# A change to a kernel

A Trainium2 kernel in raw Bass for eight cores. Each change is traced through the code before it is run; then its result is given, and at the end why.

## The inputs

From the reference program:

~~~python
D_MODEL = 1024
BATCH = 1
SEQ = 2048
DEPTH = 1
CHUNK = 64
HEAD_DIM = 64
ROPE_THETA = 10000.0
EPS = 1e-6
NEG_INF = -1e30
SWA_Q_HEADS = 8
SWA_KV_HEADS = 2
SWA_GROUP = SWA_Q_HEADS // SWA_KV_HEADS
SWA_WINDOW = 128
SWA_WINDOW_CHUNKS = SWA_WINDOW // CHUNK
SWA_Q_W = SWA_Q_HEADS * HEAD_DIM
SWA_KV_W = SWA_KV_HEADS * HEAD_DIM
SGU_GROUPS = 4
SGU_GROUP_WIDTH = 64
SGU_WIDTH = SGU_GROUPS * SGU_GROUP_WIDTH
SGU_BLOCK = 128
MEM_LEN = 256
MEM_HEADS = 4
MEM_WIDTH = MEM_HEADS * HEAD_DIM
N_BRANCHES = 3
D_FF = 4 * D_MODEL
IN_COLS = SWA_Q_W + 2 * SWA_KV_W + 2 * SGU_WIDTH + MEM_WIDTH
MIX_WIDTH = SWA_Q_W + SGU_WIDTH + MEM_WIDTH
IN_SPLITS = (SWA_Q_W, SWA_Q_W + SWA_KV_W, SWA_Q_W + 2 * SWA_KV_W,
             SWA_Q_W + 2 * SWA_KV_W + 2 * SGU_WIDTH)
kernel_name = 'hybrid_chunk_causal_gated_block'
_drawn_inputs = setup_inputs
def setup_inputs(seed: int = 0) -> dict:
    key = jax.random.key(seed)
    ks = jax.random.split(key, 24)
    f32 = jnp.float32
    nrm = lambda k, shp, scale: jax.random.normal(k, shp, f32) * scale
    gain = lambda k, shp: 1.0 + 0.02 * jax.random.normal(k, shp, f32)
    x = jax.random.normal(ks[0], (BATCH, SEQ, D_MODEL), f32)
    mem = jax.random.normal(ks[1], (BATCH, MEM_LEN, D_MODEL), f32)
    offset = jax.random.randint(ks[2], (BATCH,), 0, 65536, dtype=jnp.int32)
    positions = (offset[:, None] + jnp.arange(SEQ, dtype=jnp.int32)[None, :]).astype(jnp.int32)
    w_branch = jnp.concatenate([
        nrm(ks[13], (DEPTH, SWA_Q_W, D_MODEL), SWA_Q_W ** -0.5),
        nrm(ks[14], (DEPTH, SGU_WIDTH, D_MODEL), SGU_WIDTH ** -0.5),
        nrm(ks[15], (DEPTH, MEM_WIDTH, D_MODEL), MEM_WIDTH ** -0.5)], axis=1)
    return {
        'x': x,
        'mem': mem,
        'positions': positions,
        'attn_norm_g': gain(ks[3], (DEPTH, D_MODEL)),
        'w_in': nrm(ks[4], (DEPTH, D_MODEL, IN_COLS), D_MODEL ** -0.5),
        'swa_sinks': nrm(ks[5], (DEPTH, SWA_Q_HEADS), 1.0),
        'sgu_ln_g': gain(ks[6], (DEPTH, SGU_WIDTH)),
        'sgu_ln_b': nrm(ks[7], (DEPTH, SGU_WIDTH), 0.02),
        'sgu_w_s': nrm(ks[8], (DEPTH, SGU_GROUPS, SGU_BLOCK, SGU_BLOCK), SGU_BLOCK ** -0.5),
        'sgu_b_s': 1.0 + nrm(ks[9], (DEPTH, SGU_GROUPS, SGU_BLOCK), 0.1),
        'mem_norm_g': gain(ks[10], (DEPTH, D_MODEL)),
        'w_mem_kv': nrm(ks[11], (DEPTH, D_MODEL, 2 * MEM_WIDTH), D_MODEL ** -0.5),
        'w_gate': nrm(ks[12], (DEPTH, D_MODEL, N_BRANCHES * D_MODEL), D_MODEL ** -0.5),
        'b_gate': nrm(ks[16], (DEPTH, N_BRANCHES * D_MODEL), 0.02),
        'w_branch': w_branch,
        'w_out': nrm(ks[17], (DEPTH, D_MODEL, D_MODEL), D_MODEL ** -0.5),
        'ffn_norm_g': gain(ks[18], (DEPTH, D_MODEL)),
        'w_ff1': nrm(ks[19], (DEPTH, D_MODEL, D_FF), D_MODEL ** -0.5),
        'w_ff2': nrm(ks[20], (DEPTH, D_FF, D_MODEL), D_FF ** -0.5),
        'final_norm_g': gain(ks[21], (D_MODEL,)),
    }
def setup_inputs(seed=0):
    import zlib
    import numpy as np
    out = dict(_drawn_inputs(seed))
    spreads = {}
    factors = {'attn_norm_g': 4.737,
     'swa_sinks': 64.0,
     'sgu_ln_g': 22.508,
     'sgu_ln_b': 21.743,
     'mem_norm_g': 8.0,
     'b_gate': 8.0,
     'ffn_norm_g': 12.668,
     'final_norm_g': 7.593,
     'sgu_b_s': 3.725}
    for name, (base, spread) in spreads.items():
        noise = np.random.default_rng([zlib.crc32(name.encode()), seed]).standard_normal(out[name].shape)
        drawn = base * np.exp(spread * noise) if base else spread * noise
        out[name] = __import__('jax').numpy.asarray(drawn.astype(out[name].dtype))
    for name, factor in factors.items():
        out[name] = (out[name] * factor).astype(out[name].dtype)
    return out
~~~

## The kernel

This version passes the check below. Parts that the changes do not touch are left out, as marked.

~~~python
import concourse.bass as bass
from concourse import mybir
from contextlib import ExitStack
F32 = mybir.dt.float32
F32R = mybir.dt.float32r
I32 = mybir.dt.int32
ACT = mybir.ActivationFunctionType
ALU = mybir.AluOpType
AX = mybir.AxisListType
CORES = 8
P = 128
D = 1024
KC = D // P
SEQ = 2048
T = SEQ // CORES
CH = 64
HALO = CH
TH = HALO + T
NCH = T // CH
NT = T // P
MEM = 256
MT = MEM // P
EPS = 1e-6
SCALE = CH ** -0.5
GELU_C, GELU_S = 0.044715, 0.7978845608028654
MASKED = -1e31
WINDOWS = (0, HALO, TH - P)
FIRST, TOGETHER = 4, 4
PAIR = 2 * TH + 2 * TOGETHER * P
ATTEND = 0
Q_S, V_S, U_S, Z_S, QM_S = 4, 5, 6, 8, 10
PROJ, MEM_STRIPS, GATES, BRANCH, OUT, QUARTERS = 12, 4, 24, 8, 8, 4
# ... lines 33 to 37 left out
STRIPS = FF0 + QUARTERS * 2 * KC
HALVED = FIRST
RAW_SLOTS, W_SLOTS = 4, 4
WARM = 8
LO_AHEAD = W_SLOTS - 1
C_GATTN, C_GMEM, C_GFFN, C_GFIN = 0, 8, 16, 24
C_BGATE = 32
C_SINK = 56
C_INVF, C_SIGN, C_HALFPI, C_MASK = 60, 61, 62, 63
GAINS = 64
C_BS = GAINS
C_LNG = C_BS + 2 * P
C_LNB = C_LNG + 256
C_WS = C_LNB + 256
C_ALL = C_WS + 4 * P
ST_MAX, ST_NEGM, ST_SINKEXP, ST_SUM, ST_RDEN = 0, 4, 8, 12, 16
ST_BN, ST_LN, ST_LNRSTD = 20, 32, 36
ST_MS, ST_RSTD, ST_MEM_MS, ST_MEM_RSTD, ST_Y_MS, ST_Y_RSTD = 40, 44, 48, 50, 52, 54
ST_X1_SUM, ST_R2, ST_Y_SUM = 56, 58, 60
ST_QSCALE = 48 + 16
TWO_PI_PARTS = (6.28125, 0.00193023681640625, 5.062669515609741e-06, 7.6936233e-09)
ROUND = 12582912.0
def build(nc, xw, memT, early, weights, small, gfin, yT):
    ctx = ExitStack()
    with ctx:
        def sb(name, shape, dt=F32):
            return ctx.enter_context(nc.sbuf_tensor(name, shape, dt))
        def sem(name):
            return ctx.enter_context(nc.semaphore(name))
# ... lines 67 to 69 left out
        RAW = [sb(f"RAW{j}", [P, D]) for j in range(RAW_SLOTS)]
        W_hi = [sb(f"W_hi{j}", [P, D], F32R) for j in range(W_SLOTS)]
        W_lo = [sb(f"W_lo{j}", [P, D], F32R) for j in range(W_SLOTS)]
        XW = sb("XW", [P, GAINS + FIRST * PAIR])
        mem_x = sb("mem_x", [P, KC * MEM])
        G = sb("G", [P, GATES * T])
        C = sb("C", [P, C_ALL - GAINS])
        HB = sb("HB", [P, GATES])
        EARLY = sb("EARLY", [P, TH + P], I32)
# ... lines 79 to 85 left out
        KM, VM = sb("KM", [P, 2 * MEM]), sb("VM", [P, MT * 256])
        v_tok = sb("v_tok", [P, NCH * P])
        probsT, ff_rows = sb("probsT", [P, 1024]), sb("ff_rows", [P, 4 * T])
        st = sb("st", [P, 66])
        neg_sink = sb("neg_sink", [P, 4])
        mh, one = sb("mh", [P, 1]), sb("one", [P, 1])
        PS = ctx.enter_context(nc.psum_tensor("PS", [P, 8 * 512], F32))
        def bank(i, n=512, o=0):
            return PS[:, 512 * i + o:512 * i + o + n]
# ... lines 95 to 106 left out
        x2 = G[:, KC * T:2 * KC * T].rearrange("p (t c) -> p t c", t=NT)
        x1_tok = G[:, 2 * KC * T:3 * KC * T].rearrange("p (t c) -> p t c", t=NT)
        gain_row = mem_x[:, 0:D]
# ... lines 110 to 117 left out
        y_stored = [sem(f"y_stored{j}") for j in range(4)]
        gain_loaded = sem("gain_loaded")
        early_loaded, rest_loaded = (sem(n) for n in ("early_loaded", "rest_loaded"))
        names = """half_hi half_lo w_hi w_lo strip_done act_evicted dve_evicted setup hb_ready power_set warm_set
            x_hi h_ready x_squared x_sum x_stat x_ms x_rstd x_rows_ready x_spread x_rstd_ready
            mem_hi mem_ready mem_squared mem_sum mem_stat mem_ms mem_rstd mem_rows_ready mem_spread mem_rstd_ready
            angle_step angle trig rope_scaled q_scaled k_swapped k_step k_ready q_swapped q_step q_ready
            v_turned v_copied z_step z_y_ready z_tanh z_ready
            ln_stat ln_var ln_step ln_rstd ln_x ln_gx ln_ready sgu_mixed sgu_bias sgu_o sgu_hi sgu_ready
            scored masked row_max neg_max shifted exp_done den_done rden_done p_ready turned probsT_copied pv_done o_hi o_ready
            gate_ready term_ready merged_sum merged_hi merged_ready
            x1_ready hf_hi hf_ready x1_turned x1_copied x1_sum x1_ms r2_ready
            ff1_evicted hid_hi hid_sq hid_ready first_done x2_ready x2_sum x2_sums x2g_ready
            x2_ms y_rstd y_ready""".split()
        sig = {n: sem(n) for n in names}
        def place(h):
            return 2 * (h % 2) + h // 2
        def acc(half, t):
            return bank(4 + 2 * half + t)
        ff1_strip = lambda q, j: FF0 + q * 2 * KC + j
        ff2_strip = lambda q, m: FF0 + q * 2 * KC + KC + m
        hidden = lambda q: (M_hi, M_lo) if q % 2 == 0 else (O_hi, O_lo)
        def dve_evictions(s):
            return s - V_S + 1 - (MEM0 - QM_S if s >= MEM0 else 0)
        program = ctx.enter_context(nc.Block())
        @program.sync
        def _(sp):
            def load(s):
                if s >= FIRST + RAW_SLOTS:
                    sp.wait_ge(sig["w_lo"], s - RAW_SLOTS - FIRST + 1)
                sp.dma_start(RAW[s % RAW_SLOTS][:], weights[s - FIRST, :, :]).then_inc(raw_loaded[s % RAW_SLOTS], 16)
            half = KC * MEM // 2
            for j in range(FIRST):
                part = slice(GAINS + j * PAIR if j else 0, GAINS + (j + 1) * PAIR)
                sp.dma_start(XW[:, part], xw[:, part]).then_inc(first_loaded[j], 16)
            load(4)
            load(5)
            sp.dma_start(EARLY[:], early[:, :]).then_inc(early_loaded, 16)
            for s in range(6, 8):
                load(s)
            for j in range(2):
                part = slice(j * half, (j + 1) * half)
                sp.dma_start(mem_x[:, part], memT[:, part]).then_inc(mem_loaded[j], 16)
                load(8 + j)
            sp.dma_start(C[:], small[:, :]).then_inc(rest_loaded, 16)
            for s in range(10, FF0 + 4):
                load(s)
            sp.wait_ge(sig["turned"], NCH + NT)
            sp.dma_start(gain_row, gfin[0:1, :].partition_broadcast(P).squeeze(1)).then_inc(gain_loaded, 16)
            for s in range(FF0 + 4, STRIPS):
                load(s)
            for j in range(4):
                half, t = j % 2, j // 2
                sp.wait_ge(sig["y_ready"], j + 1)
                sp.dma_start(yT[:, 512 * j:512 * (j + 1)], x2[:, t, 512 * half:512 * (half + 1)]).then_inc(y_stored[j], 16)
            for j in range(4):
                sp.wait_ge(y_stored[j], 16)
        @program.tensor
        def _(pe):
            def product(s, k, out, hi, lo, start, stop, shared=False):
                w = slice(k * P, (k + 1) * P)
                wh, wl = W_hi[s % W_SLOTS][:, w], W_lo[s % W_SLOTS][:, w]
                pe.matmul(out, wh, hi, start=start, stop=False, skip_group_check=shared)
                pe.matmul(out, wh, lo, start=False, stop=False, skip_group_check=shared)
                return pe.matmul(out, wl, hi, start=False, stop=stop, skip_group_check=shared)
            def strip(s, out, src, pitch, first, width):
                pe.wait_ge(sig["w_lo"], s - HALVED + 1)
                for k in range(KC):
                    t = slice(k * pitch + first, k * pitch + first + width)
                    last = product(s, k, out, src[0][:, t], src[1][:, t], k == 0, k == KC - 1)
                last.then_inc(sig["strip_done"], 1)
            def bank_free(s):
                if s <= U_S:
                    pe.wait_ge(sig["act_evicted"], {V_S: 2, U_S: 1}[s])
                    return
                last = s - 4 if s - 2 in (Z_S, Z_S + 1, MEM0, MEM0 + 1) else s - 2
                if QM_S <= last < MEM0:
                    pe.wait_ge(sig["act_evicted"], last - QM_S + 6)
                else:
                    pe.wait_ge(sig["dve_evicted"], dve_evictions(last))
            def by_token(s, half, out, src, pitch, first, ready=None):
                pe.wait_ge(sig["w_lo"], s - HALVED + 1)
                for i in range(KC // 2):
# ... lines 201 to 213 left out
            def turn(out, in_):
                return pe.transpose(out, in_, ident)
            def spread(rows, out, starts, name):
                for j, t in enumerate(starts):
                    last = turn(out[:, t:t + P], rows[:, j * P:(j + 1) * P])
                last.then_inc(name, 1)
            def token_stat(src, out, starts, name):
                for j, t in enumerate(starts):
                    last = pe.matmul(out[:, j:j + 1], src[:, t:t + P], one[:], start=True, stop=True)
                last.then_inc(name, 1)
            H, O, M = (H_hi, H_lo), (O_hi, O_lo), (M_hi, M_lo)
# ... lines 225 to 238 left out
            def proj(s):
                if s >= V_S:
                    bank_free(s)
                at, width = (0, TH) if s == V_S else (HALO, T)
                strip(s, bank(4 if s == Q_S else s % 2, width), H, TH, at, width)
# ... lines 244 to 289 left out
            def swa_turn(n):
                pe.wait_ge(sig["p_ready"], (n + 1))
                for c in range(4):
                    last = turn(bank(4)[:, c * P:(c + 1) * P], probs[n % 2][:, c * P:(c + 1) * P])
                last.then_inc(sig["turned"], 1)
            def swa_pv(n):
                pe.wait_ge(sig["probsT_copied"], n + 1)
                if n == 0:
                    pe.wait_ge(sig["v_copied"], 1)
                pe.wait_ge(sig["o_ready"], n)
                for kv in range(2):
                    last = pe.matmul(bank(7)[CH * kv:CH * kv + CH, 0:256], v_tok[:, n * P + CH * kv:n * P + CH * kv + CH],
                                     probsT[:, 256 * kv:256 * kv + 256], start=True, stop=True)
                last.then_inc(sig["pv_done"], 1)
# ... lines 304 to 322 left out
            def mem_turn(t):
                pe.wait_ge(sig["p_ready"], (NCH + t + 1))
                for j in range(4 * MT):
                    last = turn(PS[:, 2048 + j * P:2048 + (j + 1) * P], probs[t % 2][:, j * P:(j + 1) * P])
                last.then_inc(sig["turned"], 1)
# ... lines 328 to 376 left out
            def strip_pair(s, outs, src, ready, late):
                for first, end in ((0, KC - late), (KC - late, KC)):
                    for j in range(2):
# ... lines 380 to 386 left out
                        if end == KC:
                            last.then_inc(sig["strip_done"], 1)
            pe.wait_ge(sig["dve_evicted"], dve_evictions(GATE0 + GATES - 1))
            strip_pair(OUT0, (bank(0, T), bank(1, T)), M, sig["merged_ready"], 2)
# ... lines 391 to 393 left out
            def ff1_bank(i):
                return bank((i + 2) % 3, T)
            def ff1(q):
                for j in range(KC):
                    i = q * KC + j
                    if i == 0:
                        pe.wait_ge(sig["x1_ready"], OUT - 1)
                        strip_pair(FF0, (ff1_bank(0), ff1_bank(1)), H, sig["hf_ready"], 1)
                    elif i >= 2:
                        if i == 2:
                            pe.wait_ge(sig["x1_ready"], OUT)
                        else:
                            pe.wait_ge(sig["ff1_evicted"], i - 2)
                        strip(ff1_strip(q, j), ff1_bank(i), H, T, 0, T)
                    if i == 3:
                        turn_x1()
            def turn_x1():
                for half in range(2):
                    for t in range(NT):
                        for j in range(4):
                            at = (4 * half + j) * T + t * P
                            last = turn(acc(half, t)[:, j * P:(j + 1) * P], x1[:, at:at + P])
                        last.then_inc(sig["x1_turned"], 1)
            def ff2(q):
                hi, lo = hidden(q)
                if q == 0:
                    pe.wait_ge(sig["x1_copied"], 4)
                for m in range(KC):
                    s, half, pair = ff2_strip(q, m), m // 4, m % 4
                    wh, wl = W_hi[s % W_SLOTS], W_lo[s % W_SLOTS]
                    pe.wait_ge(sig["w_lo"], s - HALVED + 1)
                    for t in range(NT):
                        for i in range(2):
                            k = 2 * pair + i
                            if half == 0 and t == 0:
                                pe.wait_ge(sig["hid_ready"], q * KC + k + 1)
                            tokens, cols = slice(k * T + t * P, k * T + (t + 1) * P), slice(512 * i, 512 * (i + 1))
                            begin, end = q == 0 and k == 0, q == QUARTERS - 1 and k == KC - 1
                            pe.matmul(acc(half, t), hi[:, tokens], wh[:, cols], start=begin, stop=False)
                            pe.matmul(acc(half, t), hi[:, tokens], wl[:, cols], start=False, stop=False)
                            last = pe.matmul(acc(half, t), lo[:, tokens], wh[:, cols], start=False, stop=end)
                        if t == 0 and q == QUARTERS - 1 and pair == 3:
                            last.then_inc(sig["first_done"], 1)
                    last.then_inc(sig["strip_done"], 1)
            for q in range(QUARTERS):
                ff1(q)
                ff2(q)
        @program.scalar
        def _(act):
            def split_hi(s):
                if s >= STRIPS:
                    return
                act.wait_ge(raw_loaded[s % RAW_SLOTS], 16 * (s // RAW_SLOTS))
                act.wait_ge(sig["strip_done"], s - W_SLOTS + 1)
                act.activation(W_hi[s % W_SLOTS][:], RAW[s % RAW_SLOTS][:], ACT.Copy).then_inc(sig["w_hi"], 1)
            def mean_square(src, c, n, name):
                act.activation(st[:, c:c + n], src, ACT.Copy, scale=1.0 / D, bias=EPS).then_inc(name, 1)
            def mem_hi(k):
                t = slice(k * MEM, (k + 1) * MEM)
                if k % 4 == 0:
                    act.wait_ge(mem_loaded[k // 4], 16)
                act.activation(M_hi[:, t], mem_x[:, t], ACT.Copy, scale=col(C_GMEM + k)).then_inc(sig["mem_hi"], 1)
            def x_hi(k):
                t = slice(k * TH, (k + 1) * TH)
                if k % 2 == 0:
                    act.wait_ge(first_loaded[k // 2], 16)
                act.activation(H_hi[:, t], x_at(k), ACT.Copy, scale=col(C_GATTN + k)).then_inc(sig["x_hi"], 1)
            def half_hi(k):
                j, part = k // 2, slice(k % 2 * TOGETHER * P, (k % 2 + 1) * TOGETHER * P)
                act.activation(W_hi[j][:, part], first_w(j)[:, part], ACT.Copy).then_inc(sig["half_hi"], 1)
            def evict(i):
                s = FIRST - 1 if i < TOGETHER else Q_S + i - TOGETHER
                act.wait_ge(sig["strip_done"], s + 1)
                dst = q_raw[:, i - 1, :] if i else k_raw[:]
                act.activation(dst, bank(i, T if i else TH), ACT.Copy).then_inc(sig["act_evicted"], 1)
            def evict_qm(j):
                act.wait_ge(sig["strip_done"], QM_S + j + 1)
                act.activation(qm[:, j * T:(j + 1) * T], bank((QM_S + j) % 2, T), ACT.Copy).then_inc(sig["act_evicted"], 1)
            def x_squares(j):
                t = slice(2 * j * TH, 2 * (j + 1) * TH)
                act.activation(x_sq[:, t], pairs[:, j, 0:2 * TH], ACT.Square).then_inc(sig["x_squared"], 1)
            def mem_squares(j):
                t = slice(2 * j * MEM, 2 * (j + 1) * MEM)
                if j % 2 == 0:
                    act.wait_ge(mem_loaded[j // 2], 16)
                act.activation(mem_sq[:, t], mem_x[:, t], ACT.Square).then_inc(sig["mem_squared"], 1)
# ... lines 480 to 532 left out
            def gelu_tanh():
                act.wait_ge(sig["z_y_ready"], 1)
                act.activation(z_y[:], z_y[:], ACT.Tanh, scale=GELU_S).then_inc(sig["z_tanh"], 1)
            def gate_slot(g):
                split_hi(GATE0 + g + W_SLOTS)
                act.wait_ge(sig["dve_evicted"], dve_evictions(GATE0 + g))
                act.activation(G3[:, g, :], gate_in[g % 2], ACT.Tanh, bias=HB[:, g:g + 1], scale=0.5)\
                    .then_inc(sig["gate_ready"], 1)
            def swa_exps(n):
                act.wait_ge(sig["neg_max"], n + 1)
                for c in range(4):
                    act.activation(probs[n % 2][:, c * P:(c + 1) * P], scores[:, c, 0:P], ACT.Exp, scale=SCALE,
                                   bias=st[:, ST_NEGM + c:ST_NEGM + c + 1],
                                   accum_out=st[:, ST_SUM + c:ST_SUM + c + 1]).then_inc(sig["exp_done"], 1)
                act.wait_ge(sig["shifted"], n + 1)
                act.activation(st[:, ST_SINKEXP:ST_SINKEXP + 4], st[:, ST_SINKEXP:ST_SINKEXP + 4], ACT.Exp)\
                    .then_inc(sig["exp_done"], 1)
            def mem_exps(t):
                act.wait_ge(sig["neg_max"], NCH + t + 1)
                for c in range(4):
                    act.activation(probs[t % 2][:, c * MEM:(c + 1) * MEM], scores[:, c, :], ACT.Exp,
                                   scale=st[:, ST_QSCALE + t:ST_QSCALE + t + 1],
                                   bias=st[:, ST_NEGM + c:ST_NEGM + c + 1],
                                   accum_out=st[:, ST_SUM + c:ST_SUM + c + 1]).then_inc(sig["exp_done"], 1)
            def turned_copy(i, width):
                act.wait_ge(sig["turned"], i + 1)
                act.activation(probsT[:, 0:width], PS[:, 2048:2048 + width], ACT.Copy).then_inc(sig["probsT_copied"], 1)
            def head_major(tile, k0, n, t0, width):
                return tile[:].rearrange("p (k t) -> p k t", t=T)[:, k0:k0 + n, t0:t0 + width]
            def swa_o(n):
                act.wait_ge(sig["pv_done"], n + 1)
                act.activation(head_major(O_hi, 0, 4, n * CH, CH), bank(7, 256).rearrange("p (s c) -> p s c", c=CH),
                               ACT.Copy).then_inc(sig["o_hi"], 1)
            def mem_o(t):
                act.wait_ge(sig["pv_done"], NCH + t + 1)
                act.activation(head_major(O_hi, 6, 2, t * P, P), bank(7, 256).rearrange("p (s c) -> p s c", c=P),
                               ACT.Copy).then_inc(sig["o_hi"], 1)
            def sgu_o():
                act.wait_ge(sig["sgu_o"], 1)
                act.activation(O_hi[:, 4 * T:6 * T].rearrange("p (j t) -> p j t", t=T), mixed, ACT.Copy).then_inc(sig["sgu_hi"], 1)
            def square_x2(half):
                for t in range(NT):
                    i, c = 2 * half + t, ST_Y_SUM + 2 * t + half
                    act.wait_ge(sig["x2_ready"], i + 1)
                    if half == 0:
                        act.wait_ge(sig["x1_sum"], NT)
                    else:
                        act.wait_ge(sig["x2_sum"], i - 1)
                    act.activation(ff_rows[:, 512 * t:512 * (t + 1)], x2[:, t, 512 * half:512 * (half + 1)], ACT.Square,
                                   accum_out=st[:, c:c + 1]).then_inc(sig["x2_sum"], 1)
            for g in range(GATES):
                if g == ATTEND:
                    swa_exps(0)
                gate_slot(g)
                for n in range(NCH):
                    if g == 3 * n + 2 + ATTEND:
# ... lines 589 to 608 left out
            for m in range(OUT):
                t = slice(m * T, (m + 1) * T)
                act.wait_ge(sig["x1_ready"], m + 1)
                act.activation(H_hi[:, t], x1[:, t], ACT.Copy, scale=col(C_GFFN + m)).then_inc(sig["hf_hi"], 1)
                split_hi(OUT0 + m + W_SLOTS)
            def ff1(q):
                hi = hidden(q)[0]
                for j in range(KC):
                    i = q * KC + j
                    act.wait_ge(sig["strip_done"], ff1_strip(q, j) + 1)
                    if i >= 2:
                        act.wait_ge(sig["hid_sq"], i - 1)
                    act.activation(relu[i % 2], bank((i + 2) % 3, T), ACT.Relu).then_inc(sig["ff1_evicted"], 1)
                    act.wait_ge(sig["ff1_evicted"], i + 1)
                    act.activation(hi[:, j * T:(j + 1) * T], relu[i % 2], ACT.Square).then_inc(sig["hid_hi"], 1)
                    split_hi(ff1_strip(q, j) + W_SLOTS)
                    if i in (4, 5):
                        for t in range(NT):
                            half = i - 4
                            act.wait_ge(sig["x1_turned"], 2 * half + t + 1)
                            act.activation(x1_tok[:, t, 512 * half:512 * (half + 1)], acc(half, t), ACT.Copy)\
                                .then_inc(sig["x1_copied"], 1)
                    if i in (6, 7):
                        t = i - 6
                        act.wait_ge(sig["x1_copied"], 4)
                        if t == 1:
                            act.wait_ge(sig["x1_sum"], 1)
                        act.activation(ff_rows[:], x1_tok[:, t, :], ACT.Square,
                                       accum_out=st[:, ST_X1_SUM + t:ST_X1_SUM + t + 1]).then_inc(sig["x1_sum"], 1)
            for q in range(QUARTERS):
                ff1(q)
                for m in range(KC):
                    split_hi(ff2_strip(q, m) + W_SLOTS)
                    if q == QUARTERS - 1 and m == 5:
                        square_x2(0)
            square_x2(1)
        @program.vector
        def _(dve):
            def split_lo(s):
                if s >= STRIPS:
                    return
                dve.wait_ge(sig["w_hi"], s - HALVED + 1)
                hi, lo, raw = W_hi[s % W_SLOTS], W_lo[s % W_SLOTS], RAW[s % RAW_SLOTS][:]
                dve.tensor_tensor(lo[:], raw, f32(hi[:]), ALU.subtract).then_inc(sig["w_lo"], 1)
            def rows_of(dst, c, n, ready, name):
                dve.wait_ge(ready, 1)
                dve.tensor_copy(dst[:, 0:n * P].rearrange("p (t c) -> p t c", c=P),
                                st[:, c:c + n].unsqueeze(2).to_broadcast([P, n, P])).then_inc(name, 1)
            def mem_low(k):
                t = slice(k * MEM, (k + 1) * MEM)
                dve.wait_ge(sig["mem_hi"], k + 1)
                dve.scalar_tensor_tensor(M_lo[:, t], mem_x[:, t], col(C_GMEM + k), f32(M_hi[:, t]), ALU.mult, ALU.subtract)\
                    .then_inc(sig["mem_ready"], 1)
            def x_low(k):
                t = slice(k * TH, (k + 1) * TH)
                dve.wait_ge(sig["x_hi"], k + 1)
                dve.scalar_tensor_tensor(H_lo[:, t], x_at(k), col(C_GATTN + k), f32(H_hi[:, t]), ALU.mult, ALU.subtract)\
                    .then_inc(sig["h_ready"], 1)
            def half_lo(k):
                j, part = k // 2, slice(k % 2 * TOGETHER * P, (k % 2 + 1) * TOGETHER * P)
                dve.wait_ge(sig["half_hi"], k + 1)
                dve.tensor_tensor(W_lo[j][:, part], first_w(j)[:, part], f32(W_hi[j][:, part]), ALU.subtract)\
                    .then_inc(sig["half_lo"], 1)
# ... lines 672 to 675 left out
            def fold(tile, width, i, squared, name):
                dve.wait_ge(squared, 4)
                n = width >> (i + 1)
                if i:
                    dve.wait_ge(name, i)
                dve.tensor_tensor(tile[:, 0:n], tile[:, 0:n], tile[:, n:2 * n], ALU.add).then_inc(name, 1)
# ... lines 682 to 687 left out
            def evict(s, dst, src, scale):
                dve.wait_ge(sig["strip_done"], s + 1)
                dve.tensor_tensor(dst, src, scale, ALU.mult).then_inc(sig["dve_evicted"], 1)
# ... lines 691 to 709 left out
            def scale_angles():
                dve.wait_ge(sig["trig"], 3)
                dve.tensor_tensor(SIN[:], SIN[:], x_rstd_bc[:], ALU.mult).then_inc(sig["rope_scaled"], 1)
                dve.tensor_tensor(COS[:], COS[:], x_rstd_bc[:], ALU.mult).then_inc(sig["rope_scaled"], 1)
            def turn_keys():
                dve.wait_ge(sig["k_swapped"], 4 * 16)
                dve.wait_ge(sig["rope_scaled"], 2)
                dve.tensor_tensor(k_rot[:], k_rot[:], SIN[:], ALU.mult).then_inc(sig["k_step"], 1)
                dve.tensor_tensor(k_raw[:], k_raw[:], COS[:], ALU.mult).then_inc(sig["k_step"], 1)
                dve.wait_ge(sig["k_step"], 2)
                dve.tensor_tensor(k_rot[:], k_rot[:], k_raw[:], ALU.add).then_inc(sig["k_ready"], 1)
# ... lines 721 to 730 left out
            def gelu_argument():
                dve.wait_ge(sig["dve_evicted"], QM_S - V_S)
                dve.scalar_tensor_tensor(z_y[:], z_raw[:], GELU_C, z_raw[:], ALU.mult, ALU.mult).then_inc(sig["z_step"], 1)
            def gelu_argument_rest():
                dve.wait_ge(sig["z_step"], 1)
                dve.scalar_tensor_tensor(z_y[:], z_y[:], 1.0, z_raw[:], ALU.add, ALU.mult).then_inc(sig["z_y_ready"], 1)
            def gelu_twice():
                dve.wait_ge(sig["z_tanh"], 1)
                dve.scalar_tensor_tensor(z_g[:], z_y[:], 1.0, z_raw[:], ALU.add, ALU.mult).then_inc(sig["z_ready"], 1)
# ... lines 740 to 747 left out
            def evict_tokens(s, dst, src, c):
                dve.wait_ge(sig["strip_done"], s + 2)
                for t in range(2):
                    cols = slice(256 * t, 256 * (t + 1))
                    dve.tensor_scalar(dst[:, cols], src[:, cols], st[:, c + t:c + t + 1], None, ALU.mult)\
                        .then_inc(sig["dve_evicted"], 1)
# ... lines 754 to 789 left out
            def gate_slot(g):
                if g >= 2:
                    dve.wait_ge(sig["gate_ready"], g - 1)
                evict(GATE0 + g, gate_in[g % 2], bank((GATE0 + g) % 2, T), own)
# ... lines 794 to 807 left out
            def mem_head(t):
                i = NCH + t
                dve.wait_ge(sig["scored"], i + 1)
                dve.tensor_reduce(st[:, ST_MAX:ST_MAX + 4], scores, AX.X, ALU.max).then_inc(sig["row_max"], 1)
                dve.wait_ge(sig["row_max"], i + 1)
                dve.wait_ge(sig["q_scaled"], 1)
                dve.tensor_scalar(st[:, ST_NEGM:ST_NEGM + 4], st[:, ST_MAX:ST_MAX + 4], st[:, ST_QSCALE + t:ST_QSCALE + t + 1],
                                  -1.0, ALU.mult, ALU.mult).then_inc(sig["neg_max"], 1)
            def normalise(i, width):
                p3 = probs[i % 2][:, 0:4 * width].rearrange("p (c k) -> p c k", k=width)
                dve.reciprocal(st[:, ST_RDEN:ST_RDEN + 4], st[:, ST_SUM:ST_SUM + 4]).then_inc(sig["rden_done"], 1)
                dve.wait_ge(sig["rden_done"], i + 1)
                dve.tensor_tensor(p3, p3, st[:, ST_RDEN:ST_RDEN + 4].unsqueeze(2).to_broadcast([P, 4, width]), ALU.mult)\
                    .then_inc(sig["p_ready"], 1)
            def swa_tail(n):
                dve.wait_ge(sig["exp_done"], 5 * (n + 1))
                dve.tensor_tensor(st[:, ST_SUM:ST_SUM + 4], st[:, ST_SUM:ST_SUM + 4],
                                  st[:, ST_SINKEXP:ST_SINKEXP + 4], ALU.add).then_inc(sig["den_done"], 1)
                dve.wait_ge(sig["den_done"], n + 1)
                normalise(n, P)
            def mem_tail(t):
                dve.wait_ge(sig["exp_done"], 5 * NCH + 4 * (t + 1))
                normalise(NCH + t, MEM)
            def low(k0, n, t0, width, i):
                view = lambda tile: tile[:].rearrange("p (k t) -> p k t", t=T)[:, k0:k0 + n, t0:t0 + width]
                dve.wait_ge(sig["o_hi"], i + 1)
                dve.tensor_tensor(view(O_lo), bank(7, 256).rearrange("p (s c) -> p s c", c=width), f32(view(O_hi)),
                                  ALU.subtract).then_inc(sig["o_ready"], 1)
            def layer_norm():
                dve.wait_ge(sig["z_ready"], 1)
                for t in range(NT):
                    bn, mv = slice(ST_BN + 6 * t, ST_BN + 6 * t + 6), slice(ST_LN + 2 * t, ST_LN + 2 * t + 2)
                    dve.bn_stats(st[:, bn], z_g[:, 256 * (NT + t):256 * (NT + t + 1)]).then_inc(sig["ln_stat"], 1)
                    dve.wait_ge(sig["ln_stat"], t + 1)
                    dve.bn_aggr(st[:, mv], st[:, bn]).then_inc(sig["ln_var"], 1)
# ... lines 843 to 862 left out
            def sgu_low():
                dve.wait_ge(sig["sgu_hi"], 1)
                dve.wait_ge(sig["sgu_o"], 1)
                own = lambda tile: tile[:, 4 * T:6 * T].rearrange("p (j t) -> p j t", t=T)
                dve.tensor_tensor(own(O_lo), mixed, f32(own(O_hi)), ALU.subtract)\
                    .then_inc(sig["sgu_ready"], 1)
# ... lines 869 to 914 left out
            def merged_low(m):
                t = slice(m * T, (m + 1) * T)
                dve.wait_ge(sig["merged_hi"], m + 1)
                dve.scalar_tensor_tensor(M_lo[:, t], term[m % 2][:, 0:T], 0.5, f32(M_hi[:, t]), ALU.mult, ALU.subtract)\
                    .then_inc(sig["merged_ready"], 1)
# ... lines 920 to 926 left out
            for m in range(OUT):
                t = slice(m * T, (m + 1) * T)
                dve.wait_ge(sig["strip_done"], OUT0 + m + 1)
                dve.tensor_tensor(x1[:, t], bank(m % 2, T), x_at(m, HALO), ALU.add).then_inc(sig["x1_ready"], 1)
                dve.wait_ge(sig["x1_ready"], m + 1)
                if m < OUT - 1:
# ... lines 933 to 938 left out
            def ff1(q):
                hi, lo = hidden(q)
                for j in range(KC):
                    i, t = q * KC + j, slice(j * T, (j + 1) * T)
                    dve.wait_ge(sig["ff1_evicted"], i + 1)
                    dve.tensor_tensor(hid[i % 2], relu[i % 2], relu[i % 2], ALU.mult).then_inc(sig["hid_sq"], 1)
                    dve.wait_ge(sig["hid_sq"], i + 1)
                    dve.wait_ge(sig["hid_hi"], i + 1)
                    dve.tensor_tensor(lo[:, t], hid[i % 2], f32(hi[:, t]), ALU.subtract).then_inc(sig["hid_ready"], 1)
                    split_lo(ff1_strip(q, j) + LO_AHEAD)
            def x2_of(half):
                for t in range(NT):
                    cols = slice(512 * half, 512 * (half + 1))
                    if t == 0:
                        dve.wait_ge(sig["first_done"], half + 1)
                    else:
                        dve.wait_ge(sig["strip_done"], ff2_strip(QUARTERS - 1, 4 * half + 3) + 1)
                    dve.scalar_tensor_tensor(x2[:, t, cols], acc(half, t), st[:, ST_R2 + t:ST_R2 + t + 1], x1_tok[:, t, cols],
                                             ALU.mult, ALU.add).then_inc(sig["x2_ready"], 1)
            for q in range(QUARTERS):
                ff1(q)
                if q == 0:
                    dve.wait_ge(sig["x1_sum"], NT)
                    dve.tensor_scalar(st[:, ST_R2:ST_R2 + NT], st[:, ST_X1_SUM:ST_X1_SUM + NT], 1.0 / D, EPS, ALU.mult, ALU.add)\
                        .then_inc(sig["x1_ms"], 1)
                    dve.wait_ge(sig["x1_ms"], 1)
                    dve.reciprocal(st[:, ST_R2:ST_R2 + NT], st[:, ST_R2:ST_R2 + NT]).then_inc(sig["r2_ready"], 1)
                for m in range(KC):
                    split_lo(ff2_strip(q, m) + LO_AHEAD)
                    if q == QUARTERS - 1 and m == 4:
                        dve.wait_ge(sig["r2_ready"], 1)
                        x2_of(0)
            x2_of(1)
            dve.wait_ge(gain_loaded, 16)
            for t in range(NT):
                dve.wait_ge(sig["x2_ready"], 3 + t)
                dve.wait_ge(sig["x2_sum"], 3 + t)
                dve.tensor_tensor(x2[:, t, :], x2[:, t, :], gain_row, ALU.mult).then_inc(sig["x2g_ready"], 1)
                if t == 0:
                    continue
                sums = st[:, ST_Y_SUM:ST_Y_SUM + 2 * NT].rearrange("p (t j) -> p t j", j=2)
                dve.tensor_tensor(st[:, ST_Y_MS:ST_Y_MS + NT], sums[:, :, 0], sums[:, :, 1], ALU.add).then_inc(sig["x2_sums"], 1)
            dve.wait_ge(sig["x2_sums"], 1)
            dve.tensor_scalar(st[:, ST_Y_MS:ST_Y_MS + NT], st[:, ST_Y_MS:ST_Y_MS + NT], 1.0 / D, EPS, ALU.mult, ALU.add)\
                .then_inc(sig["x2_ms"], 1)
            dve.wait_ge(sig["y_rstd"], 1)
            for j in range(4):
                half, t = j % 2, j // 2
                cols = slice(512 * half, 512 * (half + 1))
                dve.wait_ge(sig["x2g_ready"], t + 1)
                dve.tensor_scalar(x2[:, t, cols], x2[:, t, cols], st[:, ST_Y_RSTD + t:ST_Y_RSTD + t + 1], None, ALU.mult)\
                    .then_inc(sig["y_ready"], 1)
        @program.gpsimd
        def _(pool):
            def power(out, in_, width, name):
                return pool.tensor_tensor(out, in_, mh[:].to_broadcast([P, width]), ALU.pow).then_inc(name, 1)
            pool.memset(warm, 1.0).then_inc(sig["warm_set"], 1)
            pool.memset(mh[:], -0.5).then_inc(sig["power_set"], 1)
            pool.memset(one[:], 1.0).then_inc(sig["power_set"], 1)
            pool.wait_ge(sig["power_set"], 2)
            def swap_halves(dst, src, name):
                for j in range(4):
                    o = 32 * (j ^ 1)
                    pool.dma_start(dst[32 * j:32 * j + 32], src[o:o + 32]).then_inc(name, 16)
            pool.wait_ge(sig["act_evicted"], 1)
            swap_halves(k_rot, k_raw, sig["k_swapped"])
            pool.wait_ge(sig["x_ms"], 1)
            power(st[:, ST_RSTD:ST_RSTD + 3], st[:, ST_MS:ST_MS + 3], 3, sig["x_rstd"])
            pool.wait_ge(sig["act_evicted"], 5)
            swap_halves(q_rot, q_raw, sig["q_swapped"])
            pool.wait_ge(sig["mem_ms"], 1)
            power(st[:, ST_MEM_RSTD:ST_MEM_RSTD + MT], st[:, ST_MEM_MS:ST_MEM_MS + MT], MT, sig["mem_rstd"])
            for t in range(NT):
                c, v = ST_LNRSTD + t, ST_LN + 2 * t + 1
                pool.wait_ge(sig["ln_var"], t + 1)
                pool.tensor_scalar(st[:, c:c + 1], st[:, v:v + 1], 4.0 * EPS, None, ALU.add).then_inc(sig["ln_step"], 1)
                pool.wait_ge(sig["ln_step"], t + 1)
                power(st[:, c:c + 1], st[:, c:c + 1], 1, sig["ln_rstd"])
            for m in range(BRANCH):
                t3 = term[m % 2]
                pool.wait_ge(sig["term_ready"], m + 1)
                pool.tensor_tensor(t3[:, 0:T], t3[:, 0:T], t3[:, T:2 * T], ALU.add).then_inc(sig["merged_sum"], 1)
                pool.wait_ge(sig["merged_sum"], 2 * m + 1)
                pool.tensor_tensor(t3[:, 0:T], t3[:, 0:T], t3[:, 2 * T:3 * T], ALU.add).then_inc(sig["merged_sum"], 1)
            pool.wait_ge(sig["x2_ms"], 1)
            power(st[:, ST_Y_RSTD:ST_Y_RSTD + NT], st[:, ST_Y_MS:ST_Y_MS + NT], NT, sig["y_rstd"])
def layout(x, mem, positions, attn_norm_g, w_in, swa_sinks, sgu_ln_g, sgu_ln_b, sgu_w_s, sgu_b_s, mem_norm_g,
           w_mem_kv, w_gate, b_gate, w_branch, w_out, ffn_norm_g, w_ff1, w_ff2, final_norm_g):
    import numpy as np
    def feature_major(a):
        n = a.shape[0]
        return np.ascontiguousarray(a.reshape(n, KC, P).transpose(2, 1, 0)).reshape(P, KC * n)
    def strips(w):
        n = w.shape[1] // P
        return w.reshape(KC, P, n, P).transpose(2, 1, 0, 3).reshape(n, P, D)
    def blocks(w):
        return w.reshape(4, 2, P, 2, 512).transpose(3, 0, 2, 1, 4).reshape(8, P, D)
    def halves(w):
        return w.reshape(2, KC // 2, P, 256).transpose(0, 2, 1, 3).reshape(2, P, D)
    q_cols = np.concatenate([np.arange(CH) + CH * h for j in range(4) for h in (j, j + 4)])
    cols = np.concatenate([np.arange(512, 640), q_cols, np.arange(640, 1536)])
    rows = np.concatenate([q_cols, np.arange(512, D)])
    ff = []
    for q in range(QUARTERS):
        ff += [strips(w_ff1[0][:, q * D:(q + 1) * D]), blocks(w_ff2[0][q * D:(q + 1) * D])]
    w_in = w_in[0][:, cols]
    z, qm = 8 * P, 10 * P
    heads = strips(w_in[:, :z])
    first = heads[:TOGETHER].reshape(TOGETHER, P, FIRST, 2, P).transpose(2, 1, 3, 0, 4).reshape(FIRST, P, 2 * TOGETHER * P)
    weights = np.concatenate([heads[TOGETHER:], halves(w_in[:, z:qm]), strips(w_in[:, qm:]),
                              halves(w_mem_kv[0][:, 256:]), strips(w_mem_kv[0][:, :256]),
                              strips(w_gate[0]), strips(w_branch[0][rows]), strips(w_out[0])] + ff)
    chunked = lambda v: v.reshape(-1, P).T
    half = CH // 2
    freq = (10000.0 ** (-np.arange(half) / half)).astype(np.float32)
    sinks = np.repeat(swa_sinks[0].reshape(4, 2).T, CH, axis=0)
    b_s = np.repeat(sgu_b_s[0].reshape(2, 2, P).transpose(1, 0, 2).reshape(2, 2 * P), CH, axis=0)
    row = lambda v: np.broadcast_to(v.reshape(1, -1), (P, v.size))
    padded = np.concatenate([np.zeros((HALO, D), x.dtype), x[0]])
    positions = np.concatenate([np.zeros((1, HALO), positions.dtype), positions], axis=1)
    unit = np.eye(P, dtype=np.float32).view(np.int32)
    maps = []
    for c in range(CORES):
        fixed = np.zeros((P, 4), np.float32)
        fixed[:, 0] = np.tile(freq, 4)
        fixed[:, 1] = np.tile(np.repeat(np.array([-1, 1], np.float32), half), 2)
        fixed[:, 2] = np.pi / 2
        fixed[:, 3] = MASKED if c == 0 else 0.0
        small = np.concatenate([
            chunked(attn_norm_g[0]), chunked(mem_norm_g[0]), chunked(ffn_norm_g[0]), chunked(final_norm_g),
            chunked(b_gate[0]), sinks, fixed, b_s,
            row(sgu_ln_g[0]), row(sgu_ln_b[0]), sgu_w_s[0].transpose(2, 0, 1).reshape(P, 4 * P)], axis=1)
        gains, small = small[:, :GAINS], small[:, GAINS:]
        here = slice(c * T, c * T + TH)
        x_pairs = feature_major(padded[here]).reshape(P, FIRST, 2 * TH)
        xw = np.concatenate([gains, np.concatenate([x_pairs, first.transpose(1, 0, 2)], axis=2).reshape(P, FIRST * PAIR)], axis=1)
        maps.append({"xw": xw, "memT": feature_major(mem[0]),
                     "early": np.concatenate([np.broadcast_to(positions[:, here], (P, TH)), unit], axis=1), "weights": weights,
                     "small": np.ascontiguousarray(small), "gfin": np.ascontiguousarray(final_norm_g.reshape(1, D))})
    return maps
def kernel(**inputs):
# ... lines 1080 to 1084 left out
    aps = {n: nc.dram_tensor(n, a.shape, mybir.dt.from_np(a.dtype), kind="ExternalInput").ap() for n, a in maps[0].items()}
    yT = nc.dram_tensor("yT", (P, KC * T), F32, kind="ExternalOutput").ap()
    build(nc, yT=yT, **aps)
# ... lines 1088 to 1091 left out
~~~

## The check

Each version is built for the chip and then run in the instruction-level simulator with its race detector on. The run must end, and the outputs must be finite and agree with the reference within bounds. A version can fail by a data race, a semaphore race, a deadlock, NaN or inf, wrong values, a read of memory that it has not written, or a refusal by the build. The simulator fills memory that was never written with NaN and refuses most reads of bytes that still belong to an earlier tile.

## Change 1, to the kernel above

~~~diff
--- before.py
+++ after.py
@@ -127,7 +127,7 @@
             scored masked row_max neg_max shifted exp_done den_done rden_done p_ready turned probsT_copied pv_done o_hi o_ready
             gate_ready term_ready merged_sum merged_hi merged_ready
             x1_ready hf_hi hf_ready x1_turned x1_copied x1_sum x1_ms r2_ready
-            ff1_evicted hid_hi hid_sq hid_ready first_done x2_ready x2_sum x2_sums x2g_ready
+            ff1_evicted hid_hi hid_sq hid_ready first_done x2_ready x2_sum x2g_ready y_scaled
             x2_ms y_rstd y_ready""".split()
         sig = {n: sem(n) for n in names}
         def place(h):
@@ -139,6 +139,7 @@
         hidden = lambda q: (M_hi, M_lo) if q % 2 == 0 else (O_hi, O_lo)
         def dve_evictions(s):
             return s - V_S + 1 - (MEM0 - QM_S if s >= MEM0 else 0)
+        y_part = lambda j: x2[:, j // 2, 512 * (j % 2):512 * (j % 2 + 1)]
         program = ctx.enter_context(nc.Block())
         @program.sync
         def _(sp):
@@ -166,10 +167,9 @@
             sp.dma_start(gain_row, gfin[0:1, :].partition_broadcast(P).squeeze(1)).then_inc(gain_loaded, 16)
             for s in range(FF0 + 4, STRIPS):
                 load(s)
-            for j in range(4):
-                half, t = j % 2, j // 2
-                sp.wait_ge(sig["y_ready"], j + 1)
-                sp.dma_start(yT[:, 512 * j:512 * (j + 1)], x2[:, t, 512 * half:512 * (half + 1)]).then_inc(y_stored[j], 16)
+            for j in (0, 1, 3):
+                sp.wait_ge(sig["y_ready"], min(j, 2) + 1)
+                sp.dma_start(yT[:, 512 * j:512 * (j + 1)], y_part(j)).then_inc(y_stored[j], 16)
             for j in range(4):
                 sp.wait_ge(y_stored[j], 16)
         @program.tensor
@@ -418,23 +418,30 @@
                 hi, lo = hidden(q)
                 if q == 0:
                     pe.wait_ge(sig["x1_copied"], 4)
-                for m in range(KC):
+                def part(m, t):
                     s, half, pair = ff2_strip(q, m), m // 4, m % 4
                     wh, wl = W_hi[s % W_SLOTS], W_lo[s % W_SLOTS]
                     pe.wait_ge(sig["w_lo"], s - HALVED + 1)
+                    for i in range(2):
+                        k = 2 * pair + i
+                        if half == 0 and t == 0:
+                            pe.wait_ge(sig["hid_ready"], q * KC + k + 1)
+                        tokens, cols = slice(k * T + t * P, k * T + (t + 1) * P), slice(512 * i, 512 * (i + 1))
+                        begin, end = q == 0 and k == 0, q == QUARTERS - 1 and k == KC - 1
+                        pe.matmul(acc(half, t), hi[:, tokens], wh[:, cols], start=begin, stop=False)
+                        pe.matmul(acc(half, t), hi[:, tokens], wl[:, cols], start=False, stop=False)
+                        last = pe.matmul(acc(half, t), lo[:, tokens], wh[:, cols], start=False, stop=end)
+                    if t == 0 and q == QUARTERS - 1 and pair == 3:
+                        last.then_inc(sig["first_done"], 1)
+                    if t == 1:
+                        last.then_inc(sig["strip_done"], 1)
+                together = 4 if q == QUARTERS - 1 else KC
+                for m in range(together):
                     for t in range(NT):
-                        for i in range(2):
-                            k = 2 * pair + i
-                            if half == 0 and t == 0:
-                                pe.wait_ge(sig["hid_ready"], q * KC + k + 1)
-                            tokens, cols = slice(k * T + t * P, k * T + (t + 1) * P), slice(512 * i, 512 * (i + 1))
-                            begin, end = q == 0 and k == 0, q == QUARTERS - 1 and k == KC - 1
-                            pe.matmul(acc(half, t), hi[:, tokens], wh[:, cols], start=begin, stop=False)
-                            pe.matmul(acc(half, t), hi[:, tokens], wl[:, cols], start=False, stop=False)
-                            last = pe.matmul(acc(half, t), lo[:, tokens], wh[:, cols], start=False, stop=end)
-                        if t == 0 and q == QUARTERS - 1 and pair == 3:
-                            last.then_inc(sig["first_done"], 1)
-                    last.then_inc(sig["strip_done"], 1)
+                        part(m, t)
+                for t in range(NT):
+                    for m in range(together, KC):
+                        part(m, t)
             for q in range(QUARTERS):
                 ff1(q)
                 ff2(q)
@@ -579,7 +586,7 @@
                     else:
                         act.wait_ge(sig["x2_sum"], i - 1)
                     act.activation(ff_rows[:, 512 * t:512 * (t + 1)], x2[:, t, 512 * half:512 * (half + 1)], ACT.Square,
-                                   accum_out=st[:, c:c + 1]).then_inc(sig["x2_sum"], 1)
+                                   scale=1.0 / 32, accum_out=st[:, c:c + 1]).then_inc(sig["x2_sum"], 1)
             for g in range(GATES):
                 if g == ATTEND:
                     swa_exps(0)
@@ -642,6 +649,11 @@
                     if q == QUARTERS - 1 and m == 5:
                         square_x2(0)
             square_x2(1)
+            act.wait_ge(sig["x2g_ready"], 1)
+            act.wait_ge(sig["y_rstd"], 2)
+            act.activation(y_part(2), y_part(2), ACT.Copy, scale=st[:, ST_Y_RSTD + 1:ST_Y_RSTD + 2]).then_inc(sig["y_scaled"], 1)
+            act.wait_ge(sig["y_scaled"], 1)
+            act.dma_start(yT[:, 2 * 512:3 * 512], y_part(2)).then_inc(y_stored[2], 16)
         @program.vector
         def _(dve):
             def split_lo(s):
@@ -946,15 +958,14 @@
                     dve.wait_ge(sig["hid_hi"], i + 1)
                     dve.tensor_tensor(lo[:, t], hid[i % 2], f32(hi[:, t]), ALU.subtract).then_inc(sig["hid_ready"], 1)
                     split_lo(ff1_strip(q, j) + LO_AHEAD)
-            def x2_of(half):
-                for t in range(NT):
-                    cols = slice(512 * half, 512 * (half + 1))
-                    if t == 0:
-                        dve.wait_ge(sig["first_done"], half + 1)
-                    else:
-                        dve.wait_ge(sig["strip_done"], ff2_strip(QUARTERS - 1, 4 * half + 3) + 1)
-                    dve.scalar_tensor_tensor(x2[:, t, cols], acc(half, t), st[:, ST_R2 + t:ST_R2 + t + 1], x1_tok[:, t, cols],
-                                             ALU.mult, ALU.add).then_inc(sig["x2_ready"], 1)
+            def x2_of(half, t):
+                cols = slice(512 * half, 512 * (half + 1))
+                if t == 0:
+                    dve.wait_ge(sig["first_done"], half + 1)
+                else:
+                    dve.wait_ge(sig["strip_done"], ff2_strip(QUARTERS - 1, 4 * half + 3) + 1)
+                dve.scalar_tensor_tensor(x2[:, t, cols], acc(half, t), st[:, ST_R2 + t:ST_R2 + t + 1], x1_tok[:, t, cols],
+                                         ALU.mult, ALU.add).then_inc(sig["x2_ready"], 1)
             for q in range(QUARTERS):
                 ff1(q)
                 if q == 0:
@@ -967,27 +978,23 @@
                     split_lo(ff2_strip(q, m) + LO_AHEAD)
                     if q == QUARTERS - 1 and m == 4:
                         dve.wait_ge(sig["r2_ready"], 1)
-                        x2_of(0)
-            x2_of(1)
+                        for t in range(NT):
+                            x2_of(0, t)
+            sums = st[:, ST_Y_SUM:ST_Y_SUM + 2 * NT].rearrange("p (t j) -> p t j", j=2)
+            def y_of(j):
+                c = ST_Y_RSTD + j // 2
+                dve.wait_ge(sig["y_rstd"], j // 2 + 1)
+                dve.scalar_tensor_tensor(y_part(j), y_part(j), st[:, c:c + 1], gain_row[:, 512 * (j % 2):512 * (j % 2 + 1)],
+                                         ALU.mult, ALU.mult).then_inc(sig["y_ready"], 1)
+            dve.wait_ge(sig["x2_sum"], NT)
+            dve.tensor_scalar(st[:, ST_Y_MS:ST_Y_MS + NT], sums[:, :, 0], EPS, None, ALU.add).then_inc(sig["x2_ms"], 1)
             dve.wait_ge(gain_loaded, 16)
-            for t in range(NT):
-                dve.wait_ge(sig["x2_ready"], 3 + t)
-                dve.wait_ge(sig["x2_sum"], 3 + t)
-                dve.tensor_tensor(x2[:, t, :], x2[:, t, :], gain_row, ALU.mult).then_inc(sig["x2g_ready"], 1)
-                if t == 0:
-                    continue
-                sums = st[:, ST_Y_SUM:ST_Y_SUM + 2 * NT].rearrange("p (t j) -> p t j", j=2)
-                dve.tensor_tensor(st[:, ST_Y_MS:ST_Y_MS + NT], sums[:, :, 0], sums[:, :, 1], ALU.add).then_inc(sig["x2_sums"], 1)
-            dve.wait_ge(sig["x2_sums"], 1)
-            dve.tensor_scalar(st[:, ST_Y_MS:ST_Y_MS + NT], st[:, ST_Y_MS:ST_Y_MS + NT], 1.0 / D, EPS, ALU.mult, ALU.add)\
-                .then_inc(sig["x2_ms"], 1)
-            dve.wait_ge(sig["y_rstd"], 1)
-            for j in range(4):
-                half, t = j % 2, j // 2
-                cols = slice(512 * half, 512 * (half + 1))
-                dve.wait_ge(sig["x2g_ready"], t + 1)
-                dve.tensor_scalar(x2[:, t, cols], x2[:, t, cols], st[:, ST_Y_RSTD + t:ST_Y_RSTD + t + 1], None, ALU.mult)\
-                    .then_inc(sig["y_ready"], 1)
+            dve.tensor_tensor(y_part(2), y_part(2), gain_row[:, 0:512], ALU.mult).then_inc(sig["x2g_ready"], 1)
+            x2_of(1, 0)
+            for j in range(2):
+                y_of(j)
+            x2_of(1, 1)
+            y_of(3)
         @program.gpsimd
         def _(pool):
             def power(out, in_, width, name):
@@ -1021,7 +1028,11 @@
                 pool.wait_ge(sig["merged_sum"], 2 * m + 1)
                 pool.tensor_tensor(t3[:, 0:T], t3[:, 0:T], t3[:, 2 * T:3 * T], ALU.add).then_inc(sig["merged_sum"], 1)
             pool.wait_ge(sig["x2_ms"], 1)
-            power(st[:, ST_Y_RSTD:ST_Y_RSTD + NT], st[:, ST_Y_MS:ST_Y_MS + NT], NT, sig["y_rstd"])
+            for t in range(NT):
+                c, other, own = ST_Y_RSTD + t, ST_Y_MS + t, ST_Y_SUM + 2 * t + 1
+                pool.wait_ge(sig["x2_sum"], NT + t + 1)
+                pool.tensor_scalar(st[:, c:c + 1], st[:, own:own + 1], st[:, other:other + 1], -0.5, ALU.add, ALU.pow)\
+                    .then_inc(sig["y_rstd"], 1)
 def layout(x, mem, positions, attn_norm_g, w_in, swa_sinks, sgu_ln_g, sgu_ln_b, sgu_w_s, sgu_b_s, mem_norm_g,
            w_mem_kv, w_gate, b_gate, w_branch, w_out, ffn_norm_g, w_ff1, w_ff2, final_norm_g):
     import numpy as np
~~~

### Trace

1. Hunks in order.
 - Names: `x2_sums` leaves, `y_scaled` enters, and `x2g_ready` moves.
 - `y_part(j)` names `x2[:, j//2, 512*(j%2) : +512]`.
 - SP stores j = 0, 1, 3 with `y_ready` thresholds 1, 2, 3.
 - PE `ff2`: the body becomes `part(m, t)`. In the last quarter m = 4..7 runs entirely for t=0, then for t=1. This touches banks 4 to 7, `strip_done`, `first_done` and the W slots.
 - ACT: `square_x2` gains `scale=1.0/32`. A new tail scales `y_part(2)` and stores it, touching `y_rstd`, `x2g_ready`, `y_scaled` and `y_stored[2]`.
 - DVE: `x2_of(half, t)`, a new `y_of(j)`, a one-step `ST_Y_MS`, and a reordered tail.
 - Pool: two `tensor_scalar` add/pow instructions replace the one power, touching `x2_sum` and `y_rstd`.

2. Does the new PE order starve on weights? In q=3, part(7, 0) runs before strip_done for m=4 exists. It waits for `w_lo` of strip STRIPS-1. On ACT, `split_hi(STRIPS-1)` waits for `strip_done >= STRIPS-1-4+1 = STRIPS-4`. Strip q=3, m=3 is index STRIPS-5, so its t=1 part raises the count to exactly STRIPS-4. That strip is inside the `together` loop, before any m=4 part. ACT issues this split at its m=3 trip, ahead of `square_x2(0)`. DVE issues `split_lo(ff2_strip(3,4)+3)`, the same strip, before its `first_done` wait. The cycle does not form.

3. Are four strips held at once safe in the slots? m = 4..7 occupy four consecutive indices, so four distinct slots with `W_SLOTS` = 4. Any later split returns at `s >= STRIPS`. Nothing overwrites them before the t=1 pass. For q = 0..2, `together` is 8 and the second loop is empty, so the old order stands.

4. Accumulation groups. acc(1,0) is bank 6 and acc(1,1) is bank 7. `begin` needs q == 0 and k == 0, once per bank. `end` falls at q=3, k=7, i.e. m=7, i=1, for each t. Each group owns its own bank, so interchanging t and m cannot clear another group's bits. `hid_ready` is waited on only for half 0, t=0. All eight are met by m=3, before half 1 starts, and tensor order carries them over to t=1.

5. `first_done`: incremented after m=3, t=0 (1) and m=7, t=0 (2). `x2_of(0,0)` waits for 1 and `x2_of(1,0)` for 2. `x2_of(0,1)` waits for `strip_done` STRIPS-4, after m=3, t=1. `x2_of(1,1)` waits for STRIPS, after m=7, t=1. Could DVE collide with PE in a bank? While DVE reads bank 6, PE writes bank 7. While it reads banks 4 and 5, PE is in 6 or 7 (or 5 while DVE reads 4). The PSUM page of the Trainium skill makes the hazard one of the same bank and quadrant, and these are different banks. MATMULs complete in order, so the increment on the last matmul covers the group.

6. DVE tail. `x2_sum >= 2` is met once ACT has squared both half-0 pieces. ACT waited for `x2_ready` 1 and 2 for these, and DVE raised both at its m=4 trip before reaching this wait. Then `ST_Y_MS` (52, 53) = `sums[:, :, 0]` (60, 62) + EPS. The writers of 60 and 62 are the two squares with c = 60+2t+0. Both are complete, so the read is of written bytes.

7. `y_part(2)` times gain: x2[:,1,0:512] was written by `x2_of(0,1)` on the same engine. The Vector page of the Trainium skill warns that a DVE read after a DVE write needs a semaphore. Is there one? `x2_sum >= 2` follows ACT's wait for `x2_ready >= 2`, so the write had completed. ACT's read of those bytes is also finished. `gain_loaded` 16 precedes the gain read, and its DMA depends only on `turned`, which happened long before.

8. `x2_of(1,0)` raises `x2_ready` to 3. ACT's i=2 waits for 3 and for `x2_sum >= 1`, which protects ff_rows[0:512], then writes st 61 and raises `x2_sum` to 3. Pool t=0 waits for `x2_ms` and `x2_sum >= 3`, and computes (st[61] + st[52]) pow -0.5 into 54. `y_rstd` becomes 1. DVE `y_of(0)` and `y_of(1)` wait for 1.
 Does `y_of(1)` see the `x2_of(1,0)` result? `y_rstd` 1 implies `x2_sum` 3, which implies `x2_ready` 3, so yes. ACT's square read is also complete before the in-place write. DVE waits here before issuing `x2_of(1,1)`, but nothing in the chain for t=0 needs `x2_ready` 4, so no deadlock.

9. `x2_of(1,1)` raises `x2_ready` to 4. ACT i=3 then waits for `x2_sum >= 2`, writes 63, and raises the count to 4. Pool t=1 waits for 4, combines 63 and 53 into 55, and `y_rstd` reaches 2. `y_of(3)` waits for j//2+1 = 2 and reads x2[:,1,512:1024], ordered by the same chain. `y_ready` is 1, 2, 3 for j = 0, 1, 3, matching SP's thresholds.

10. ACT tail. It waits for `x2g_ready` 1, so the gain product has landed, and for `y_rstd` 2, so column 55 is written. It rewrites x2[:,1,0:512] while DVE may rewrite x2[:,1,512:1024]; the bytes are disjoint. The DMA issues after `y_scaled` 1, which closes the write-to-DMA edge. `y_stored[2]` is incremented by that DMA alone, and SP still waits for all four at 16.

11. Column overlap: DVE reads 60 and 62 and ACT later writes 61 and 63. Those are different columns, and ACT's write to 61 follows `x2_ready` 3, raised by a later DVE instruction.

12. Arithmetic. Square of x/32 is x²/1024, so both halves sum to mean square with D = 1024. EPS is added once, in 52 and 53. `y_of` gives x2·rstd·gain. For j=2 the gain slice is 0:512 with rstd of t=1, as needed. The removed 1/D multiplication is fully replaced. yT columns 512*j receive `y_part(j)`, the old mapping.

13. Legality. Pool operands are all SBUF [P,1]; a pointer scalar beside an immediate is an ordinary tensor_scalar form, and `mem_head` uses it on DVE. Pool already runs ALU.pow in tensor_tensor; the Trainium skill does not say anything against it in tensor_scalar. All DVE operands start in partition 0, so no quadrant clash arises. ACT may issue a plain HWDGE DMA. The semaphore count is unchanged. The local `own` in the Pool function does not shadow DVE's.

14. Left-out parts (`strip_pair`, `terms` and the rest) are not touched and decide nothing here. Among the removed waits, `x2_ready` 3+t and `x2_sum` 3+t are replaced by Pool's `x2_sum` NT+t+1 for `y_of`, and by DVE's `x2_sum` NT for the gain product; `x2_sums` disappears with its instruction.

15. Weighing. No fault was found. The riskiest new access is the in-place `y_of(1)` over data DVE itself just wrote, closed by `dve.wait_ge(sig["y_rstd"], j // 2 + 1)` through Pool's `x2_sum` wait. A small doubt remains over add/pow with a pointer on Pool. The forecast is that this version passes.

Verdict before the run: it passes the check (chance of passing: 90 in 100).

### Result

The version was refused by the build.

~~~text
AssertionError: tensor_scalar on nc.gpsimd: op0=add and op1=pow must each be one of bypass, add, subtract, mult, max, min, is_equal, is_gt, is_ge, is_le, is_lt, the Pool engine's TENSOR_SCALAR op set (neuron-cc: NCC_IXCG966 "Instruction engine check failed (Pool)"; a bit-vector op pair is a Vector-engine-only form there, NCC_IBIR766). not_equal and the bit-vector ops run on nc.vector.tensor_scalar; divide, pow, mod and abs_max on neither engine's tensor_scalar
  line 1098, in kernel: build(nc, yT=yT, **aps)
  line 998, in build: @program.gpsimd
  line 1034, in _: pool.tensor_scalar(st[:, c:c + 1], st[:, own:own + 1], st[:, other:other + 1], -0.5, ALU.add, ALU.pow)\
~~~

## Trying a fix

The build refuses a Pool `tensor_scalar` with `op0=add` and `op1=pow`. `pow` is outside Pool's op set for that form, and the message rules it out on the Vector engine's `tensor_scalar` as well. Line 1034 is the instruction that change 1 put in the Pool tail to form `(ST_Y_SUM + ST_Y_MS) ** -0.5`. Step 13 of the trace took Pool's `ALU.pow` in `tensor_tensor` as leave to use it here. The helper `power` is the form that already built, with the exponent read from `mh`. A repair has to keep one rstd per token tile: add the two columns with `tensor_tensor`, then call `power` on the sum. The second instruction reads what the first wrote, so it needs a count between them, here a restored `x2_sums`. The other printed Pool `tensor_scalar`, in the `ln_step` line, uses only `add` and stays legal.

~~~diff
--- before.py
+++ after.py
@@ -128,5 +128,5 @@
             gate_ready term_ready merged_sum merged_hi merged_ready
             x1_ready hf_hi hf_ready x1_turned x1_copied x1_sum x1_ms r2_ready
-            ff1_evicted hid_hi hid_sq hid_ready first_done x2_ready x2_sum x2g_ready y_scaled
+            ff1_evicted hid_hi hid_sq hid_ready first_done x2_ready x2_sum x2_sums x2g_ready y_scaled
             x2_ms y_rstd y_ready""".split()
         sig = {n: sem(n) for n in names}
@@ -1032,6 +1032,8 @@
                 c, other, own = ST_Y_RSTD + t, ST_Y_MS + t, ST_Y_SUM + 2 * t + 1
                 pool.wait_ge(sig["x2_sum"], NT + t + 1)
-                pool.tensor_scalar(st[:, c:c + 1], st[:, own:own + 1], st[:, other:other + 1], -0.5, ALU.add, ALU.pow)\
-                    .then_inc(sig["y_rstd"], 1)
+                pool.tensor_tensor(st[:, c:c + 1], st[:, own:own + 1], st[:, other:other + 1], ALU.add)\
+                    .then_inc(sig["x2_sums"], 1)
+                pool.wait_ge(sig["x2_sums"], t + 1)
+                power(st[:, c:c + 1], st[:, c:c + 1], 1, sig["y_rstd"])
 def layout(x, mem, positions, attn_norm_g, w_in, swa_sinks, sgu_ln_g, sgu_ln_b, sgu_w_s, sgu_b_s, mem_norm_g,
            w_mem_kv, w_gate, b_gate, w_branch, w_out, ffn_norm_g, w_ff1, w_ff2, final_norm_g):
~~~

Both replacement instructions use forms that Pool already runs: the `merged_sum` add and the width-1 `power` of `ln_rstd`. Waiting for `x2_sums` at t + 1 closes the read after write in columns 54 and 55, and `y_rstd` still reaches 1 and 2 only when each result has landed. The cost is one more semaphore than the kernel had. The refusal came before any simulation, so a race in the reordered tail could still show, though the recount found none. Chance of passing: 88 in 100.

The patched version passed the check.

The run confirms that the two instruction forms build and that the reordered tail passes in the simulator; the patched version was not run on a chip. The patch cures the fault. It gives up the fusion: each token tile now takes two Pool instructions with a wait on `x2_sums` between them, which orders the second's read of its operand after the first's write. The add could also be a Pool `tensor_scalar` as in the `ln_step` line, but with a pointer scalar, a form that no run tested.

## Why change 1 failed

The rule that decides the case comes from the build's message: every operation of a Pool `tensor_scalar` must belong to that instruction's own set, whatever the engine accepts in its other instructions. The assertion fires while `build` traces the Pool block, at the first trip of the loop, so no order or value in the tail had been tested by then. Before the change these lines were protected by `power`, which takes the exponent as a tensor operand.

On a chip. The build refuses this version, so no program exists and nothing reaches a chip.

The trace in hindsight. Step 13 went wrong. It called the new form "an ordinary tensor_scalar form" because `mem_head` uses a pointer and an immediate on DVE, but that instruction has `ALU.mult, ALU.mult` and shows nothing about pow on Pool. It then argued from "Pool already runs ALU.pow in tensor_tensor", which carries acceptance from one instruction to another. Step 15 kept it as "a small doubt" and ranked an ordered access as riskier. Step 7 is also too narrow where it says that the gain DMA "depends only on `turned`": SP issues it after earlier loads that wait for `w_lo`. The refusal does not turn on this.

The printed code gave a strong hint, though not the rule itself. The kernel memsets `mh` to -0.5 and broadcasts it as a tensor just to take a power, and in the layer norm loop Pool does `tensor_scalar` with `ALU.add` and a separate `power`, with a semaphore between them. Fusing these put `ALU.pow` into a `tensor_scalar`, and that was the form to question.

The patched version keeps the PE order, the ACT tail, the DVE tail and Pool's own `x2_sum` waits, so its run agrees with the thresholds of steps 8 and 9. Step 13's "The semaphore count is unchanged" held for the change; the patched version has one more.

To carry over. When a change writes a `tensor_scalar` with an ALU operation that is new to it, for example by fusing two instructions, check each operation against that instruction's own set for the engine that runs it; `ALU.pow` accepted in `tensor_tensor` does not make it legal in `tensor_scalar`.
